# A change to a kernel

A Trainium2 kernel in Tile. Each change is traced through the code before it is run; then its result is given, and at the end why.

## The inputs

From the reference program:

~~~python
D_MODEL = 1024
BATCH = 1
SEQ = 128
DEPTH = 2
DEC_BATCH = 1
DEC_SEQ = 1024
PAST_LEN = 128
GRID_W = 64
HD = 64
SCALE = 1.0 / math.sqrt(HD)
BLK = 128
H_A = 8
KV_A = 2
G_A = H_A // KV_A
WINDOW = 128
D_A = H_A * HD
D_LRU = 512
LRU_BLOCKS = 8
LRU_BW = D_LRU // LRU_BLOCKS
CONV_W = 4
LRU_C = 8.0
H_C = 4
DV_C = 2 * HD
D_C = H_C * DV_C
N_BRANCH = 3
ROPE_BASE = 10000.0
ROPE_FREQS = HD // 4
EPS = 1e-6
SPLIT_SIZES = (D_A, KV_A * HD, KV_A * HD, D_A,
               D_LRU, D_LRU,
               H_C * 2 * HD, H_C * 2 * HD, D_C, D_C,
               N_BRANCH * D_MODEL)
IN_COLS = sum(SPLIT_SIZES)
kernel_name = "hybrid_dit_swa_rglru_diffattn_step"
~~~

The reference program's inputs, by name, type and shape:

~~~text
x_prompt: float32 [1, 128, 1024]
x_sample: float32 [1, 1024, 1024]
cache_a_k: float32 [1, 2, 128, 2, 64]
cache_a_v: float32 [1, 2, 128, 2, 64]
cache_c_k: float32 [1, 2, 128, 4, 2, 64]
cache_c_v: float32 [1, 2, 128, 4, 128]
state_lru: float32 [1, 2, 2, 512]
c: float32 [1, 1024]
c_ctx: float32 [1024]
norm_g: float32 [2, 1024]
mod_w: float32 [2, 1024, 3072]
mod_b: float32 [2, 3072]
w_in: float32 [2, 1024, 7424]
qn_a: float32 [2, 64]
kn_a: float32 [2, 64]
sink_a: float32 [2, 8]
conv_w: float32 [2, 4, 512]
conv_b: float32 [2, 512]
lru_wa: float32 [2, 2, 8, 64, 64]
lru_ba: float32 [2, 2, 512]
lru_wx: float32 [2, 2, 8, 64, 64]
lru_bx: float32 [2, 2, 512]
lru_lam: float32 [2, 2, 512]
qn_c: float32 [2, 64]
kn_c: float32 [2, 64]
lam_q1: float32 [2, 64]
lam_k1: float32 [2, 64]
lam_q2: float32 [2, 64]
lam_k2: float32 [2, 64]
subln_c: float32 [2, 128]
w_br_a: float32 [2, 512, 1024]
w_br_b: float32 [2, 512, 1024]
w_br_c: float32 [2, 512, 1024]
w_out: float32 [2, 1024, 1024]
~~~

## The kernel

This version passes the check below. Parts that the changes do not touch are left out, as marked.

~~~python
import math
from contextlib import ExitStack
import numpy as np
import concourse.bass as bass
import concourse.tile as tile
from concourse import mybir
from concourse._compat import with_exitstack
F32 = mybir.dt.float32
F32R = mybir.dt.float32r
I32 = mybir.dt.int32
AF = mybir.ActivationFunctionType
ALU = mybir.AluOpType
AX = mybir.AxisListType
DM = 1024
DEPTH = 2
NTOK = 1152
NT = 9
KT = 8
EPS = 1e-6
NEG = -1.0e30
HPO = 2000
TPO = 1500
MPO = 0
MPW = -1000
MPP = 1600
LPO = 2500
MLAG = 1
LAG2 = (7, 8)
MODN = (10, 13, 16, 19)
LRUN = (0, 2, 4, 5)
STO = 12
MODW = ((0, 1), (0, 4), (0, 7), (1, 1), (1, 4), (1, 7), (2, 1), (2, 4))
WUK = 1
XPOS = 1
XT = 'EDT'
XT3 = 'ET'
BGQ = (2, 2, 2, 3, 2, 1)
BG0 = (6, 2, 2, 1, 1, 0)
BGA = (3, 2, 2, 2, 2, 2)
RINGS = {"S": 26, "P": 7, "T": 2, "Q": 2, "W": 7, "D": 3, "E": 2, "cx": 1, "tab": 1}
CQA, CKA, CVA, CGA, CXB, CGB, CQC, CKC, CVC, CGC, CMG = (
    0, 512, 640, 768, 1280, 1792, 2304, 2816, 3328, 3840, 4352)
R_NG, R_MB, R_CW, R_CB, R_BA, R_BX, R_LM, R_ST, R_SL = 0, 8, 32, 48, 52, 60, 68, 76, 84
@with_exitstack
def hybrid_dit_kernel(ctx, tc, I, O):
    nc = tc.nc
    PSUM = bass.MemoryType.PSUM
    big = ctx.enter_context(tc.tile_pool(name="big", bufs=1))
    psp = ctx.enter_context(tc.tile_pool(name="ps", bufs=1, space=PSUM))
    drp = ctx.enter_context(tc.tile_pool(name="dr", bufs=1, space=bass.MemoryType.DRAM))
    PSB = {"s": 4, "t": 3, "o": 1}
    def ps(tag, *shape):
        return psp.tile([128] + list(shape), F32, tag=tag, name="ps_" + tag, bufs=PSB[tag])
    def tl(tag, *shape, bufs=1):
        return big.tile([128] + list(shape), F32, tag=tag, name=tag, bufs=bufs)
    def al(tag, name, *shape):
        return big.tile([128] + list(shape), F32, tag=tag, name=name, bufs=RINGS[tag])
    def r(ap):
        return ap.bitcast(F32R)
    def bc(ap, axis, n):
        sl = [slice(None)] * axis + [None]
        ap = ap[tuple(sl)]
        shp = list(ap.shape)
        shp[axis] = n
        return ap.to_broadcast(shp)
    V, A, Pq, T = nc.vector, nc.scalar, nc.gpsimd, nc.tensor
    def dma(out, in_):
        nc.sync.dma_start(out=out, in_=in_)
    def acopy(out, in_, scale=1.0):
        A.activation(out=out, in_=in_, func=AF.Copy, scale=scale)
    def tt(e, out, a, b, op):
        e.tensor_tensor(out=out, in0=a, in1=b, op=op)
    def ts(e, out, a, s1, op0, s2=None, op1=None):
        if op1 is None:
            e.tensor_scalar(out=out, in0=a, scalar1=s1, scalar2=None, op0=op0)
        else:
            e.tensor_scalar(out=out, in0=a, scalar1=s1, scalar2=s2, op0=op0, op1=op1)
    def stt(out, a, s, b, op0, op1):
        V.scalar_tensor_tensor(out=out, in0=a, scalar=s, in1=b, op0=op0, op1=op1)
    ident = tl("ident", 128)
    one = tl("one", 1)
    xres = drp.tile([NT, 128, DM], F32, name="xres")
    osp = [drp.tile([4, 128, NTOK], F32, name=f"osp{b}") for b in range(3)]
    xsp, gsp = (drp.tile([4, 128, NTOK], F32, name=n) for n in ("xsp", "gsp"))
    V.memset(one, 1.0)
    def rsqrt(x, n, scale, eps=None):
# ... lines 87 to 95 left out
        for _ in range(3):
# ... lines 97 to 99 left out
        return y
    def split(hi, lo, raw, eh="A", el="P"):
        if eh == "A":
            acopy(r(hi), raw)
        else:
            V.tensor_copy(r(hi), raw)
        tt(Pq if el == "P" else V, r(lo), raw, hi, ALU.subtract)
    def ws_load(wcols, kt):
        raw = al("W", "wsraw", kt, 128)
        wcols(raw)
        hi, lo = al("W", "wsh", kt, 128), al("W", "wsl", kt, 128)
        split(hi, lo, raw)
        return hi, lo
    def w_in_cols(l, c0):
        def f(lo):
            dma(lo, I["w_in"][l, :, c0:c0 + 128].rearrange("(k p) n -> p k n", p=128))
        return f
    def mm3(out, lh, ll, rh, rl, first, last):
        T.matmul(out=out, lhsT=r(lh), rhs=r(rh), start=first, stop=False)
        T.matmul(out=out, lhsT=r(lh), rhs=r(rl), start=False, stop=False)
        T.matmul(out=out, lhsT=r(ll), rhs=r(rh), start=False, stop=last)
    class Lay:
        pass
    def hchunk(L, c, k):
        return L.hh[k][:, 3 * c:3 * c + 3, :], L.hl[k][:, 3 * c:3 * c + 3, :]
    def ws_chunk(L, hi, lo, c):
        p = ps("s", 384)
        for k in range(KT):
            a, b = hchunk(L, c, k)
            mm3(p, hi[:, k, :], lo[:, k, :], a, b, k == 0, k == KT - 1)
        return p
    def ws_gemm(L, wcols, consume):
        hi, lo = ws_load(wcols, KT)
        for c in range(3):
            consume(c, ws_chunk(L, hi, lo, c))
    def layer_vectors(l):
        D = Ls[l].D = Lay()
# ... lines 137 to 159 left out
    def layer_scalars(D):
# ... lines 161 to 170 left out
        V.tensor_reduce(out=lamc[:, 0:2], in_=pr, axis=AX.X, op=ALU.add)
# ... lines 172 to 184 left out
        t0, t1, t2, t3 = (lnt[:, i, :] for i in range(4))
# ... lines 186 to 192 left out
        NS = 9
        ts(V, t3, t2, 1.0 / (2 * NS + 1), ALU.mult, 1.0 / (2 * NS - 1), ALU.add)
        for n in range(NS - 2, -1, -1):
            tt(V, t3, t3, t2, ALU.mult)
            ts(V, t3, t3, 1.0 / (2 * n + 1), ALU.add)
        tt(V, t3, t3, t1, ALU.mult)
        ts(V, t3, t3, 2.0, ALU.mult)
        ts(V, t0, lm, -1.0, ALU.mult, 0.0, ALU.max)
# ... lines 201 to 203 left out
    def silu_c():
# ... lines 205 to 207 left out
        dma(rows[8:16, :], I["c_ctx"].rearrange("(k n) -> k n", n=128))
        p = ps("t", 128)
        T.transpose(p, rows, ident)
        cv, th, sc = tl("cv", 2, 8), tl("thc", 2, 8), tl("sc", 8, 2)
        V.tensor_copy(cv.rearrange("p s k -> p (s k)"), p[:, 0:16])
# ... lines 213 to 215 left out
        return sc
    def mod_rows(D, b0, n):
        pr = ps("s", 128 * n)[0:2, :]
        for k0 in range(0, KT, 2):
            w = al("S", "modw", 2, 128 * n)
            dma(w, I["mod_w"][D.l, k0 * 128:(k0 + 2) * 128, b0 * 128:(b0 + n) * 128].rearrange("(k p) n -> p k n", p=128))
            for k in (k0, k0 + 1):
                T.matmul(out=pr, lhsT=sc[:, k, :], rhs=w[:, k - k0, :], start=(k == 0), stop=(k == KT - 1))
            if k < KT - 1:
                yield
        row = al("D", "mrow", 128 * n)[0:2, :]
        acopy(row, pr)
        p = ps("t", n, 2)
        for b in range(n):
            T.transpose(p[:, b, :], row[:, 128 * b:128 * b + 128], ident[0:2, 0:2])
        for s in range(2):
            tt(V, D.modt[:, b0:b0 + n, s], p[:, :, s], D.cols[:, R_MB + b0:R_MB + b0 + n], ALU.add)
        yield
    def mod_chunk(D, b0, n, tag):
        acc = al(tag, "macc", 2, 128 * n)
        m = 3 if tag == "S" else 2
        for k0 in range(0, KT, m):
            k1 = min(k0 + m, KT)
            w = al(tag, "modw", k1 - k0, 128 * n)
            dma(w, I["mod_w"][D.l, k0 * 128:k1 * 128, b0 * 128:(b0 + n) * 128].rearrange("(k p) n -> p k n", p=128))
            for k in range(k0, k1):
                for s in range(2):
                    c = sc[:, k, s:s + 1]
                    if k == 0:
                        ts(V, acc[:, s, :], w[:, k - k0, :], c, ALU.mult)
                    else:
                        stt(acc[:, s, :], w[:, k - k0, :], c, acc[:, s, :], ALU.mult, ALU.add)
        with tc.high_priority(offset=MPP):
            p = ps("t", n, 2)
            for b in range(n):
                for s in range(2):
                    T.matmul(out=p[:, b, s:s + 1], lhsT=acc[:, s, b * 128:(b + 1) * 128], rhs=one,
                             start=True, stop=True)
            for s in range(2):
                tt(V, D.modt[:, b0:b0 + n, s], p[:, :, s], D.cols[:, R_MB + b0:R_MB + b0 + n], ALU.add)
    def mod_gs(D, k0, k1):
        for s in range(2):
            stt(D.gs[:, s, k0:k1], D.modt[:, 8 + k0:8 + k1, s], 1.0, D.cols[:, R_NG + k0:R_NG + k1],
                ALU.add, ALU.mult)
    def alloc_h(L):
        hs = [al("S", "h", 9, 128) for _ in range(2 * KT)]
        L.hh, L.hl = hs[0::2], hs[1::2]
    def to_h(L, c, k, xn, tags):
        D = L.D
        p = ps(tags[k % len(tags)], 3, 128)
        for t in range(3):
            T.transpose(p[:, t, :], xn(t, k), ident)
        for (t0, t1, s) in (((0, 1, 1), (1, 3, 0)) if c == 0 else ((0, 3, 0),)):
            if k % 4 == 3:
                ts(V, p[:, t0:t1, :], p[:, t0:t1, :], D.gs[:, s, k:k + 1], ALU.mult, D.modt[:, k, s:s + 1], ALU.add)
            else:
                A.activation(out=p[:, t0:t1, :], in_=p[:, t0:t1, :], func=AF.Identity,
                             scale=D.gs[:, s, k:k + 1], bias=D.modt[:, k, s:s + 1])
        a, b = hchunk(L, c, k)
        split(a, b, p, "A", "V")
    def load_unit_consts(L):
        l = L.l
        tab = tl("tab", 20, 64)
        L.cos, L.sin, L.gain = tab[:, 0:8], tab[:, 8:16], tab[:, 16:20]
        dma(L.cos, I["ropecos"].rearrange("(i p) n -> p i n", p=128))
        dma(L.sin, I["ropesin"].rearrange("(i p) n -> p i n", p=128))
        for i, nm in enumerate(("qn_c", "kn_c", "qn_a", "kn_a")):
            dma(L.gain[:, i, :], I[nm][l:l + 1, :].to_broadcast([128, 64]))
    def load_wu(L, groups, early=False):
        src = I["w_in"][L.l].rearrange("(k p) n -> p k n", p=128)
        raws, w = [], []
        def conv(raw):
            m = raw.shape[1]
            hi, lo = al("W", "uwh", m, 384), al("W", "uwl", m, 384)
            split(hi, lo, raw, "A", "P")
            return [(hi[:, j, :], lo[:, j, :]) for j in range(m)]
        for k0 in (0, 3, 6):
            m = min(3, KT - k0)
            raw = al("W", "wuraw", m, 384)
            for g, c0 in enumerate(groups):
                dma(raw[:, :, 128 * g:128 * g + 128], src[:, k0:k0 + m, c0:c0 + 128])
            raws.append(raw)
            if not early:
                w += conv(raws.pop())
        for raw in raws:
            w += conv(raw)
        return w
    def tok_gemm(L, i, w):
        p = ps("s", 384)
        for k in range(KT):
            mm3(p, L.hh[k][:, i, :], L.hl[k][:, i, :], w[k][0], w[k][1], k == 0, k == KT - 1)
        return p
    def qk_rows(L, i0, pss, gains, dsts, eng=None):
        Pe = eng or Pq
        nt, nh = len(pss), 2 * len(gains)
        raw, tmp = al("D", "qkraw", nt, nh, 64), al("D", "qktmp", nt, nh, 64)
        rs = tl("qkss", 12, bufs=2)[:, 0:nt * nh]
        f2 = lambda ap: ap.rearrange("p t h d -> p (t h) d")
        for t in range(nt):
            acopy(raw[:, t, :, :], pss[t][:, 0:64 * nh].rearrange("p (h d) -> p h d", d=64))
        A.activation(out=tmp, in_=raw, func=AF.Square)
        V.tensor_reduce(out=rs, in_=f2(tmp), axis=AX.X, op=ALU.add)
        y = rsqrt(rs, nt * nh, 1.0 / 64)
        tt(V, f2(raw), f2(raw), bc(y, 2, 64), ALU.mult)
        g0 = 0
        while g0 < len(gains):
            g1 = g0
            while g1 < len(gains) and gains[g1] == gains[g0]:
                g1 += 1
            hs = slice(2 * g0, 2 * g1)
            g = L.gain[:, gains[g0], :][:, None, None, :].to_broadcast([128, nt, 2 * (g1 - g0), 64])
            tt(Pe, raw[:, :, hs, :], raw[:, :, hs, :], g, ALU.mult)
            g0 = g1
        t0 = 1 if i0 == 0 else 0
        n = nt - t0
        b0 = i0 + t0 - 1
        ra = raw.rearrange("p t h (a s f) -> p t h a s f", a=2, s=2)
        ta = tmp.rearrange("p t h (a s f) -> p t h a s f", a=2, s=2)
        sa = L.sin.rearrange("p i (a s f) -> p i a s f", a=2, s=2)
        for t in range(t0, nt):
            for s in range(2):
                sinb = sa[:, i0 + t - 1, None, :, s, :].to_broadcast([128, nh, 2, 16])
                tt(Pe, ta[:, t, :, :, s, :], ra[:, t, :, :, 1 - s, :], sinb, ALU.mult)
        cosb = L.cos[:, b0:b0 + n, None, :].to_broadcast([128, n, nh, 64])
        tt(Pe, raw[:, t0:nt, :, :], raw[:, t0:nt, :, :], cosb, ALU.mult)
        for g, dst in enumerate(dsts):
            hs = slice(2 * g, 2 * g + 2)
            if dst is None:
                dst = raw[:, :, hs, :]
            elif t0:
                Pe.tensor_copy(dst[:, 0, :, :], raw[:, 0, hs, :])
            tt(Pe, dst[:, t0:nt, :, :], raw[:, t0:nt, hs, :], tmp[:, t0:nt, hs, :], ALU.add)
        return raw
    def put_k(d0, d1, p):
        lo, up = slice(0, 64), slice(64, 128)
        acopy(r(d0[lo]), p[lo])
        acopy(r(d1[up]), p[up])
        tt(V, r(d0[up]), p[lo], d0[lo], ALU.subtract)
        tt(V, r(d1[lo]), p[up], d1[up], ALU.subtract)
    def q_conv(src, nb):
        e = al("E", "qdup", nb, 2, 64)
        V.tensor_copy(e[:, :, 0, :], src)
        acopy(e[:, :, 1, :], src)
        q = al("Q", "qhl", 2, nb, 128)
        p = ps("t", nb, 128)
        for b in range(nb):
            T.transpose(p[:, b, :], e[:, b, :, :].rearrange("p s d -> p (s d)"), ident)
        acopy(r(q[:, 0]), p)
        tt(V, r(q[:, 1]), p, q[:, 0], ALU.subtract)
        return q
    def gate_silu(L, c0, put):
        gate = al("S", "gate", NTOK)
        def f(c, p):
            t = al("D", "gt", 384)
            A.activation(out=t, in_=p, func=AF.Tanh, scale=0.5)
            stt(gate[:, c * 384:(c + 1) * 384], t, 1.0, p, ALU.add, ALU.mult)
        hi, lo = ws_load(w_in_cols(L.l, c0), KT)
        put(gate)
        for c in range(3):
            f(c, ws_chunk(L, hi, lo, c))
            yield
    class Unit:
        pass
    def c_groups(h):
        return [CQC + 128 * h, CKC + 128 * h, CVC + 128 * h]
    def qkv_gemm(L, u, w, gains, okey, oval, eng=None):
        u.q, u.kr, u.vr = al("S", "uq", 9, 2, 64), al("S", "ukr", 9, 2, 64), al("S", "uvr", 9, 128)
        for i0 in range(0, 9, 3):
            pss = []
            for t in range(3):
                p = tok_gemm(L, i0 + t, w)
                acopy(u.vr[:, i0 + t, :], p[:, 256:384])
                pss.append(p)
                if t < 2:
                    yield
            ii = slice(i0, i0 + 3)
            qk_rows(L, i0, pss, gains, [u.q[:, ii, :, :], u.kr[:, ii, :, :]], eng)
            if i0 == 0:
                dma(okey, u.kr[:, 0, :, :])
                dma(oval, u.vr[:, 0, :])
            yield
    def k_conv(u, cache, kdst):
        kc = al("E", "kc", 128)
        dma(kc, cache)
        kt = lambda i: u.kr[:, i, :, :].rearrange("p h d -> p (h d)")
        for c in range(3):
            p = ps("t", 3, 128)
            for t in range(3):
                b = 3 * c + t
                T.transpose(p[:, t, :], kt(b + 1) if b < 8 else kc, ident)
            for d0, d1, s, n in kdst(3 * c, 3):
                put_k(d0, d1, p[:, s:s + n, :])
        p = ps("t", 128)
        T.transpose(p, kt(0), ident)
        u.x = al("cx", "xkv", 4, 128)
        u.xk = [u.x[:, 0], u.x[:, 1]]
        put_k(u.xk[0], u.xk[1], p)
    def v_conv(u, cache, pair=False):
        u.xv = [u.x[:, 2], u.x[:, 3]]
        u.v = [al("S", "uv", 9, 128) for _ in range(2)]
        vc = al("E", "vc", 128)
        dma(vc, cache)
        for dst, src in (([v[:, 0:8, :] for v in u.v], u.vr[:, 1:9, :]),
                         ([v[:, None, :] for v in u.xv], u.vr[:, 0:1, :]),
                         ([v[:, 8:9, :] for v in u.v], vc[:, None, :])):
            if pair:
                for m in range(2):
                    split(dst[m][:, :, 0:64], dst[m][:, :, 64:128], src[:, :, 64 * m:64 * m + 64], "V", "P")
            else:
                split(dst[0], dst[1], src, "V", "P")
    def c_kconv(L, u, h):
        u.k = [al("S", "ck", 9, 128) for _ in range(2)]
        k_conv(u, I["cache_c_k"][0, L.l, :, h, :, :].rearrange("t m d -> t (m d)"),
               lambda b0, n: [(u.k[0][:, b0:b0 + n, :], u.k[1][:, b0:b0 + n, :], 0, n)])
    def c_probs(L, u, i, q, t):
        sm = tl("csm", 16, bufs=3)
        mx = sm[:, 0:6].rearrange("p (a b) -> p a b", a=2)
        m, nm = sm[:, 6:8], sm[:, 8:10]
        l1, al_ = sm[:, 10:11], sm[:, 11:12]
        Ss = []
        for mp in range(2):
            S = al("P", "P", 1152)
            Ss.append(S)
            qh, ql = r(q[:, 0, 2 * t + mp, :]), r(q[:, 1, 2 * t + mp, :])
            for c in range(3 if i else 1):
                n = 384 if i else 128
                kk = r(u.k[mp][:, 3 * c:3 * c + 3, :] if i else u.xk[mp])
                p = ps("s", n)
                T.matmul(out=p, lhsT=qh, rhs=kk, start=True, stop=False)
                T.matmul(out=p, lhsT=ql, rhs=kk, start=False, stop=True)
                V.tensor_scalar(out=S[:, n * c:n * c + n], in0=p, scalar1=1.0, scalar2=NEG,
                                op0=ALU.mult, op1=ALU.max, accum_out=mx[:, mp, c:c + 1])
        n = 1152 if i else 128
        if i:
            V.tensor_reduce(out=m, in_=mx, axis=AX.X, op=ALU.max)
            ts(V, nm, m, -0.125, ALU.mult)
        else:
            ts(V, nm, mx[:, :, 0], -0.125, ALU.mult)
        l0 = u.l0[:, i:i + 1]
        for mp, acc in ((1, l1), (0, l0)):
            A.activation(out=Ss[mp][:, 0:n], in_=Ss[mp][:, 0:n], func=AF.Exp, scale=0.125,
                         bias=nm[:, mp:mp + 1], accum_out=acc)
        V.reciprocal(al_, l1)
        stt(al_, l0, L.D.lamc[:, 3:4], al_, ALU.mult, ALU.mult)
        stt(Ss[0][:, 0:n], Ss[1][:, 0:n], al_, Ss[0][:, 0:n], ALU.mult, ALU.add)
        return Ss[0]
    def c_pv(L, u, tiles, Ps):
        w = 128 * len(tiles)
        nb = 1 if tiles[0] == 0 else 9
        po = ps("o", w)
        for b0 in range(0, nb, 2):
            n = min(2, nb - b0)
            p = ps("t", n, w)
            for b in range(n):
                for j, Pm in enumerate(Ps):
                    T.transpose(p[:, b, j * 128:(j + 1) * 128], Pm[:, (b0 + b) * 128:(b0 + b + 1) * 128], ident)
            pt = al("T", "PT", 2, n, w)
            th, tlo = pt[:, 0], pt[:, 1]
            acopy(r(th), p)
            tt(V, r(tlo), p, th, ALU.subtract)
            for b in range(n):
                kb = b0 + b
                vh, vl = u.xv if nb == 1 else (u.v[0][:, kb, :], u.v[1][:, kb, :])
                mm3(po, vh, vl, th[:, b, :], tlo[:, b, :], kb == 0, kb == nb - 1)
        acopy(u.o[:, tiles[0] * 128:tiles[0] * 128 + w], po)
    def c_finish(L, u, h):
        sq = al("T", "sq", 1152)
        A.activation(out=sq, in_=u.o, func=AF.Square)
        p = ps("t", 9)
        for i in range(9):
            T.matmul(out=p[:, i:i + 1], lhsT=sq[:, i * 128:(i + 1) * 128], rhs=one, start=True, stop=True)
        e2 = tl("e2", 9)
        stt(e2, u.l0, EPS, u.l0, ALU.mult, ALU.mult)
        y = rsqrt(p, 9, 1.0 / 128, e2)
        for c in range(3):
            pb = ps("t", 3, 128)
            for t in range(3):
                i = 3 * c + t
                T.matmul(out=pb[:, t, :], lhsT=y[:, i:i + 1].to_broadcast([128, 128]), rhs=ident, start=True, stop=True)
            oc = u.o[:, c * 384:(c + 1) * 384].rearrange("p (t n) -> p t n", t=3)
            stt(oc, oc, L.D.sub1, pb, ALU.mult, ALU.mult)
            tt(Pq, u.o[:, c * 384:(c + 1) * 384], u.o[:, c * 384:(c + 1) * 384],
               u.gate[:, c * 384:(c + 1) * 384], ALU.mult)
        dma(osp[2][h], u.o)
    KROW = ((0, 1, 8, 2, 3, 8, 4, 5, 6), (5, 6, 7, 8))
    WIN = ((0, 0, 3, 2), (0, 0, 4, 0), (0, 1, 4, 0), (0, 3, 4, 0),
           (0, 4, 4, 0), (0, 5, 4, 4), (1, 0, 4, 5), (1, 1, 3, 0))
    def a_kconv(L):
        l, u = L.l, L.ua
        t1 = [al("S", "ak", 9, 128) for _ in range(2)]
        t2 = al("S", "ak2", 2, 4, 128)
        u.k = [(t1[kv], t2[:, kv]) for kv in range(2)]
        def kdst(b0, n):
            out = []
            for row in range(2):
                pos = 0
                while pos < len(KROW[row]):
                    b = KROW[row][pos]
                    if not b0 <= b < b0 + n:
                        pos += 1
                        continue
                    m = 1
                    while b + m < b0 + n and KROW[row][pos + m:pos + m + 1] == (b + m,):
                        m += 1
                    out.append((u.k[0][row][:, pos:pos + m, :], u.k[1][row][:, pos:pos + m, :], b - b0, m))
                    pos += m
            return out
        k_conv(u, I["cache_a_k"][0, l].rearrange("t m d -> t (m d)"), kdst)
    def a_gemm2(L):
        u, w = L.ua, L.wu2
        u.qs = [u.q] + [al("S", "aq", 9, 2, 64) for _ in range(3)]
        for i0 in range(0, 9, 2):
            n = min(2, 9 - i0)
            pss = []
            for t in range(n):
                pss.append(tok_gemm(L, i0 + t, w))
                if t < n - 1:
                    yield
            qk_rows(L, i0, pss, (2, 2, 2), [u.qs[g][:, i0:i0 + n, :, :] for g in (1, 2, 3)])
            yield
    def a_probs(L, g, tiles, q):
        u = L.ua
        kv, nt = g // 2, len(tiles)
        sm = tl("asm", 5, 4, bufs=3)
        mx, nm, ls, es, rc = (sm[:, j, 0:2 * nt] for j in range(5))
        Ps = []
        for t, i in enumerate(tiles):
            nb, m0 = 1, None
            if i:
                row, k0, nb, m0 = WIN[i - 1]
            n = nb * 128
            S2 = al("P", "PA", 2, 512)
            for j in range(2):
                b = 2 * t + j
                S = S2[:, j, 0:n]
                Ps.append(S)
                p = ps("s", n)
                kk = r(u.k[kv][row][:, k0:k0 + nb, :] if i else u.xk[kv])
                T.matmul(out=p, lhsT=r(q[:, 0, b, :]), rhs=kk, start=True, stop=False)
                T.matmul(out=p, lhsT=r(q[:, 1, b, :]), rhs=kk, start=False, stop=True)
                if m0 is None:
                    V.tensor_scalar(out=S, in0=p, scalar1=1.0, scalar2=NEG, op0=ALU.mult, op1=ALU.max,
                                    accum_out=mx[:, b:b + 1])
                else:
                    V.tensor_tensor_reduce(out=S, in0=p, in1=L.mask[:, m0:m0 + nb, :].rearrange("p a b -> p (a b)"),
                                           op0=ALU.add, op1=ALU.max, scale=1.0, scalar=NEG, accum_out=mx[:, b:b + 1])
        two = lambda ap: ap[:, 2 * g:2 * g + 2][:, None, :].to_broadcast([128, nt, 2])
        tj = lambda ap: ap.rearrange("p (t j) -> p t j", j=2)
        tt(V, tj(mx), tj(mx), two(L.D.sink8), ALU.max)
        ts(V, nm, mx, -0.125, ALU.mult)
        tt(V, tj(es), tj(nm), two(L.D.sink), ALU.add)
        A.activation(out=es, in_=es, func=AF.Exp)
        for b, S in enumerate(Ps):
            A.activation(out=S, in_=S, func=AF.Exp, scale=0.125, bias=nm[:, b:b + 1], accum_out=ls[:, b:b + 1])
        tt(V, ls, ls, es, ALU.add)
        V.reciprocal(rc, ls)
        for b, S in enumerate(Ps):
            if b < 2:
                acopy(S, S, scale=rc[:, b:b + 1])
            else:
                ts(V, S, S, rc[:, b:b + 1], ALU.mult)
        return Ps
    def a_pv(L, g, tiles, Ps, Oa):
        u = L.ua
        kv, nt = g // 2, len(tiles)
        po = ps("o", nt, 2, 128)
        for t, i in enumerate(tiles):
            if i == 0:
                vs = [u.xv[kv]]
            else:
                row, k0, nb, m0 = WIN[i - 1]
                vs = [u.v[kv][:, b, :] for b in KROW[row][k0:k0 + nb]]
            for b0 in range(0, len(vs), 2):
                n = min(2, len(vs) - b0)
                p = ps("t", n, 256)
                for b in range(n):
                    for j in range(2):
                        T.transpose(p[:, b, 128 * j:128 * j + 128],
                                    Ps[2 * t + j][:, (b0 + b) * 128:(b0 + b + 1) * 128], ident)
                pt = al("T", "PT", 2, n, 256)
                th, tlo = pt[:, 0], pt[:, 1]
                acopy(r(th), p)
                tt(V, r(tlo), p, th, ALU.subtract)
                for b in range(n):
                    kb = b0 + b
                    for k, x in enumerate((th, tlo)):
                        T.matmul(out=po[:, t, :, :], lhsT=r(vs[kb]), rhs=r(x[:, b, :]), start=kb + k == 0,
                                 stop=k == 1 and kb == len(vs) - 1)
        i = tiles[0]
        for j in range(2):
            h0, h1 = slice(64 * j, 64 * j + 64), slice(64 - 64 * j, 128 - 64 * j)
            oj = Oa[h0, i * 128:(i + nt) * 128].rearrange("p (t n) -> p t n", t=nt)
            acopy(oj, po[h1, :, j, :], scale=0.5)
            stt(oj, po[h0, :, j, :], 0.5, oj, ALU.mult, ALU.add)
    def a_finish(L, g, Oa):
        for c in range(3):
            s = slice(384 * c, 384 * c + 384)
            tt(Pq, Oa[:, s], Oa[:, s], L.gates[g][:, s], ALU.mult)
        dma(osp[0][g], Oa)
    GR = ((0,), (1, 2), (3, 4), (5, 6), (7, 8))
    def unit_phase(L):
# ... lines 617 to 620 left out
        def flush():
            nonlocal pend, done
            d, done = done, None
            if pend:
                pend()
                pend = None
            if d:
                d()
        def start(h):
            u = Unit()
            if h < 4:
                L.units.append(u)
                return qkv_gemm(L, u, L.wu, (0, 1), O["nck"][0, l, :, h, :, :], O["ncv"][0, l, :, h, :],
                                V if h == 0 else None)
            L.ua = u
            return qkv_gemm(L, u, L.wu, (2, 3), O["nak"][0, l], O["nav"][0, l].rearrange("t v d -> t (v d)"))
        def background():
            for h in range(4):
                L.wu = load_wu(L, c_groups(h + 1) if h < 3 else a_groups)
                yield from start(h + 1)
                yield from gate_silu(L, CGC + 128 * h, lambda gate, u=L.units[h]: setattr(u, "gate", gate))
            L.wu2 = load_wu(L, [CQA + 128, CQA + 256, CQA + 384])
            yield from a_gemm2(L)
            for g in range(4):
                yield from gate_silu(L, CGA + 128 * g, L.gates.append)
                if g:
                    yield from lru_x(L, g - 1)
            yield from lru_x(L, 3)
        def step(n):
            for _ in range(n):
                next(bg, None)
        def fg(f, *args):
            with tc.high_priority(offset=HPO):
                return f(*args)
        for _ in start(0):
            pass
        bg = background()
        step(BG0[0])
        fg(c_kconv, L, L.units[0], 0)
        for h in range(4):
            u = L.units[h]
            u.l0 = tl("l0", 9, bufs=2)
            qn = BGQ if h else BG0
            if h:
                step(qn[0])
            fg(v_conv, u, I["cache_c_v"][0, l, :, h, :])
            for g, tiles in enumerate(GR):
                n = len(tiles)
                q = fg(q_conv, u.q[:, tiles[0]:tiles[0] + n, :, :].rearrange("p t m d -> p (t m) d"), 2 * n)
                Ps = [fg(c_probs, L, u, tiles[0], q, 0)]
                fg(flush)
                if n == 2:
                    Ps.append(fg(c_probs, L, u, tiles[1], q, 1))
                def pend(u=u, tiles=tiles, Ps=Ps, h=h, g=g):
                    if g == 0:
                        u.o = al("P", "O", 1152)
                    c_pv(L, u, tiles, Ps)
                    if g == 4:
                        nonlocal done
                        done = lambda: c_finish(L, u, h)
                step(qn[g + 1])
            if h < 3:
                fg(c_kconv, L, L.units[h + 1], h + 1)
            else:
                fg(a_kconv, L)
        u = L.ua
        fg(v_conv, u, I["cache_a_v"][0, l].rearrange("t v d -> t (v d)"), True)
        fg(flush)
        L.mask = al("P", "mask", 9, 128)
        dma(L.mask, I["mask"].rearrange("p (a b) -> p a b", a=9))
        step(BGA[0])
        for g in range(4):
            for n, tiles in enumerate(GR):
                i, m = tiles[0], len(tiles)
                q = fg(q_conv, (u.qs[g] if g else u.q)[:, i:i + m, :, :].rearrange("p t h d -> p (t h) d"), 2 * m)
                Ps = fg(a_probs, L, g, tiles, q)
                fg(flush)
                def pend(g=g, n=n, tiles=tiles, Ps=Ps):
                    if n == 0:
                        L.Oa = al("P", "Oa", 1152)
                    a_pv(L, g, tiles, Ps, L.Oa)
                    if n == 4:
                        nonlocal done
                        done = lambda o=L.Oa: a_finish(L, g, o)
                step(BGA[n + 1])
        fg(flush)
        fg(flush)
        for _ in bg:
            pass
    def lru_x(L, ct):
        def fx(c, p):
            t = al("D", "xt", 384)
            acopy(t, p)
            dma(xsp[ct][:, 384 * c:384 * c + 384], t)
        def fg(c, p):
            d = al("D", "gxt", 2, 384)
            t, g = d[:, 0], d[:, 1]
            A.activation(out=t, in_=p, func=AF.Tanh, scale=0.5)
            stt(g, t, 1.0, p, ALU.add, ALU.mult)
            dma(gsp[ct][:, 384 * c:384 * c + 384], g)
        for f, c0 in ((fx, CXB), (fg, CGB)):
            hi, lo = ws_load(w_in_cols(L.l, c0 + 128 * ct), KT)
            for c in range(3):
                f(c, ws_chunk(L, hi, lo, c))
                yield
    def lru(L, ct):
# ... lines 727 to 733 left out
        V.memset(wr, 0.0)
        for k, nm in enumerate(("lru_wa", "lru_wx")):
            for b in range(2):
                s = slice(64 * b, 64 * b + 64)
                dma(wr[s, 2 * k:2 * k + 2, s], I[nm][l, :, 2 * ct + b, :, :].rearrange("d c e -> c d e"))
        split(wh, wl, wr)
        cw = lambda j: cols[:, R_CW + 4 * j + ct:R_CW + 4 * j + ct + 1]
        u = al("T", "lu", NTOK)
        ts(V, u, x, cw(2), ALU.mult, cols[:, R_CB + ct:R_CB + ct + 1], ALU.add)
        for j in (0, 1, 3):
            for (a0, a1) in ((0, 128), (128, NTOK)):
                t0, t1 = (a0, a1 - 1) if j == 3 else (a0 + 2 - j, a1)
                stt(u[:, t0:t1], x[:, t0 + j - 2:t1 + j - 2], cw(j), u[:, t0:t1], ALU.mult, ALU.add)
        ra = [al("P", "lr", NTOK) for _ in range(2)]
        ri = [al("P", "li", NTOK), al("S", "li", NTOK)]
        for c in range(3):
            s = slice(384 * c, 384 * c + 384)
            uhl = al("D", "luhl", 2, 384)
            split(uhl[:, 0, :], uhl[:, 1, :], u[:, s])
            for d in range(2):
                for k, (dst, hb) in enumerate(((ra, D.hba), (ri, D.hbx))):
                    p = ps("t", 384)
                    m = 2 * k + d
                    mm3(p, wh[:, m, :], wl[:, m, :], uhl[:, 0, :], uhl[:, 1, :], True, True)
                    A.activation(out=dst[d][:, s], in_=p, func=AF.Tanh, scale=0.5,
                                 bias=hb[:, 4 * d + ct:4 * d + ct + 1])
                stt(ri[d][:, s], ri[d][:, s], 1.0, u[:, s], ALU.add, ALU.mult)
        av = []
        for d in range(2):
            kc, nk = D.kcol[:, 4 * d + ct:4 * d + ct + 1], D.nkcol[:, 4 * d + ct:4 * d + ct + 1]
            a = al("T", "la", NTOK)
            av.append(a)
            A.activation(out=a, in_=ra[d], func=AF.Exp, scale=nk, bias=nk)
            A.activation(out=ra[d], in_=ra[d], func=AF.Tanh, scale=kc, bias=kc)
        for d in range(2):
            for c in range(2):
                s = slice(576 * c, 576 * c + 576)
                t = al("D", "lt2", 576)
                A.activation(out=t, in_=av[d][:, s], func=AF.Square)
# ... lines 773 to 775 left out
        for d in range(2):
# ... lines 777 to 779 left out
            for (a0, a1, ini) in ((0, 128, 0.0), (128, NTOK, st)):
                if d == 0:
                    s = slice(a0, a1)
                else:
                    s = slice(a1 - 1, a0 - 1 if a0 else None, -1)
                V.tensor_tensor_scan(out=ra[d][:, s], data0=a[:, s], data1=ri[d][:, s], initial=ini,
                                     op0=ALU.mult, op1=ALU.add)
# ... lines 787 to 790 left out
        for c in range(3):
            s = slice(384 * c, 384 * c + 384)
            g = al("D", "lg", 384)
            dma(g, gsp[ct][:, s])
            stt(res[:, s], res[:, s], 0.5, g, ALU.mult, ALU.mult)
        dma(osp[1][ct], res)
    def state_out(L):
        p = ps("t", 128)
        T.transpose(p[0:8, :], L.D.fin, ident)
        so = al("D", "so", 128)
        V.tensor_copy(so[0:8, :], p[0:8, :])
        dma(O["nst"][0, L.l].rearrange("d (k n) -> (d k) n", n=128), so[0:8, :])
    OTAG = {2: "SSSSSSSS", 0: "PPTTSSSS", 1: "SSSSSSSS"}
    def load_o(L, br):
        out = []
        for k in range(4):
            hi, lo = al(OTAG[br][2 * k], "oh", NTOK), al(OTAG[br][2 * k + 1], "ol", NTOK)
            out.append((hi, lo))
            dma(lo, osp[br][k])
            acopy(r(hi), lo)
            tt(V if k % 2 else Pq, r(lo), lo, hi, ALU.subtract)
        return out
    def wbr_cols(l, br, j):
        nm = ("w_br_a", "w_br_b", "w_br_c")[br]
        cs = slice(j * 128, (j + 1) * 128)
        def f(lo):
            dma(lo, I[nm][l, :, cs].rearrange("(k p) n -> p k n", p=128))
        return f
    YTAG = ["P", "P", "P", "P", "S", "Q", "Q", "tab"]
    def tail_merge(L, br, j, c, mw, m):
        p = ws_chunk(L, mw[0], mw[1], c)
        A.activation(out=m, in_=p, func=AF.Tanh, scale=0.5)
    def tail_branch(L, order, j, c, ohl, wb, m):
        p2 = ps("s", 384)
        cs = slice(c * 384, (c + 1) * 384)
        for k in range(4):
            mm3(p2, wb[:, 0, k, :], wb[:, 1, k, :], ohl[k][0][:, cs], ohl[k][1][:, cs], k == 0, k == 3)
        yj = L.yr[j][:, cs]
        if order == 0:
            stt(yj, m, 1.0, p2, ALU.add, ALU.mult)
        else:
            stt(p2, m, 1.0, p2, ALU.add, ALU.mult)
            tt(V, yj, yj, p2, ALU.add)
    def wbr_load(L, br, j):
        raw = al("W", "wbraw", 4, 128)
        wbr_cols(L.l, br, j)(raw)
        wb = al("W", "wb", 2, 4, 128)
        split(wb[:, 0], wb[:, 1], raw)
        return wb
    MTAG = ("E", "E", "cx")
    def tail_step(L, br, order, j, o, lag):
        mw = ws_load(w_in_cols(L.l, CMG + 1024 * br + 128 * j), KT)
        wb = wbr_load(L, br, j)
        if order == 0:
            L.yr.append(al(YTAG[j], "yr", NTOK))
        for c in range(3):
            m = al(MTAG[c], "mg", 384)
            tail_merge(L, br, j, c, mw, m)
            def branch(c=c, m=m):
                tail_branch(L, order, j, c, o[br], wb, m)
# ... lines 851 to 853 left out
    def y_split(L, j, c):
        if c == 0:
            th, tlo = {5: "SP", 6: "PP", 7: "QQ"}.get(j, "SS")
            L.y.append((al(th, "yh", NTOK), al(tlo, "yl", NTOK)))
        yh, yl = L.y[j]
        s = slice(384 * c, 384 * c + 384)
        split(yh[:, s], yl[:, s], L.yr[j][:, s], "A", "P" if (j + c) % 3 == 0 and j < 6 else "V")
# ... lines 861 to 875 left out
    def gate_rows(D, q4, dst):
        for s in range(2):
            p = ps("t", 2, 128)
            for k in range(2):
                T.matmul(out=p[:, k, :], lhsT=D.modt[:, 16 + 2 * q4 + k, s:s + 1].to_broadcast([128, 128]),
                         rhs=ident, start=True, stop=True)
            acopy(dst[:, s, :], p.rearrange("p k n -> p (k n)"), scale=0.5)
    def x_in(l, i):
        if l:
            return xres[i]
        return I["x_prompt"][0] if i == 0 else I["x_sample"][0, (i - 1) * 128:i * 128, :]
    def load_wo(L, q4, tag):
        w = []
        for k0 in (0, 4):
            raw = al("W", "woraw", 4, 256)
            dma(raw, I["w_out"][L.l, k0 * 128:(k0 + 4) * 128, q4 * 256:(q4 + 1) * 256]
                .rearrange("(k p) n -> p k n", p=128))
            hi, lo = al(tag, "woh", 4, 256), al(tag, "wol", 4, 256)
            split(hi, lo, raw, "V", "P")
            w += [(hi[:, j, :], lo[:, j, :]) for j in range(4)]
        return w
# ... lines 897 to 956 left out
                        def xn(t, k, xas=xas, xl=xl):
                            if k < 6:
                                return xas[t][:, k * 128:(k + 1) * 128]
                            return xl[:, t, (k - 6) * 128:(k - 5) * 128]
# ... lines 961 to 963 left out
    for l in range(DEPTH):
        L = Lay()
# ... lines 966 to 968 left out
    def drive(*gens):
        for g in gens:
            next(g, None)
    L = Ls[0]
# ... lines 973 to 977 left out
    def load_x(i):
        xs[i] = al("S", "x0", 1024)
        dma(xs[i], x_in(0, i))
    xq = al("T", "xsq", 1024)
    def norm_x(c):
        ss = tl("ssq0", 4, bufs=3)
        for t in range(3):
            A.activation(out=xq, in_=xs[3 * c + t], func=AF.Square, accum_out=ss[:, t:t + 1])
        y = rsqrt(ss[:, 0:3], 3, 1.0 / DM)
        for t in range(3):
            ts(V, xs[3 * c + t], xs[3 * c + t], y[:, t:t + 1], ALU.mult)
    for n, b0 in enumerate((0, 8, 4, 12)):
        g = mod_rows(L.D, b0, 4)
        for _ in range(3):
            drive(vec, g)
        for _ in vec:
# ... lines 994 to 1013 left out
    for l in range(DEPTH):
        L = Ls[l]
# ... lines 1016 to 1050 left out
_INS = ['x_prompt', 'x_sample', 'cache_a_k', 'cache_a_v', 'cache_c_k', 'cache_c_v', 'state_lru',
# ... lines 1052 to 1054 left out
_OUTS = [('yp', (1, 128, 1024)), ('ys', (1, 1024, 1024)), ('nak', (1, 2, 128, 2, 64)), ('nav', (1, 2, 128, 2, 64)),
         ('nck', (1, 2, 128, 4, 2, 64)), ('ncv', (1, 2, 128, 4, 128)), ('nst', (1, 2, 2, 512))]
def _consts():
    f = np.float32
    T = 1024
    row = np.repeat(np.arange(T // 64), 64).astype(f)
    col = np.tile(np.arange(64), T // 64).astype(f)
# ... lines 1062 to 1073 left out
def kernel(**inputs):
# ... lines 1075 to 1077 left out
    arrays, I, Od = {}, {}, {}
    src = {n: np.ascontiguousarray(inputs[n]) for n in _INS}
    src.update(_consts())
    for name, a in src.items():
        arrays[f"in_{name}_dram"] = a
        I[name] = nc.dram_tensor(f"in_{name}_dram", a.shape, mybir.dt.from_np(a.dtype), kind="ExternalInput").ap()
    for i, (name, shape) in enumerate(_OUTS):
        Od[name] = nc.dram_tensor(f"out_{i}_dram", shape, F32, kind="ExternalOutput").ap()
# ... lines 1086 to 1090 left out
~~~

## The check

Each version is built for the chip and then run in the instruction-level simulator with its race detector on. The run must end, and the outputs must be finite and agree with the reference within bounds. A version can fail by a data race, a semaphore race, a deadlock, NaN or inf, wrong values, a read of memory that it has not written, or a refusal by the build. The simulator fills memory that was never written with NaN and refuses most reads of bytes that still belong to an earlier tile. Tile gives a tile its slot at its first write; tiles of one tag take their slots in the order in which the code first writes them, while other ready work may be reordered; a deadlock over slots is found when the kernel is built.

## Change 1, to the kernel above

~~~diff
--- before.py
+++ after.py
@@ -346,23 +346,22 @@
                 Pe.tensor_copy(dst[:, 0, :, :], raw[:, 0, hs, :])
             tt(Pe, dst[:, t0:nt, :, :], raw[:, t0:nt, hs, :], tmp[:, t0:nt, hs, :], ALU.add)
         return raw
-    def put_k(d0, d1, p):
-        lo, up = slice(0, 64), slice(64, 128)
-        acopy(r(d0[lo]), p[lo])
-        acopy(r(d1[up]), p[up])
-        tt(V, r(d0[up]), p[lo], d0[lo], ALU.subtract)
-        tt(V, r(d1[lo]), p[up], d1[up], ALU.subtract)
-    def q_conv(src, nb):
-        e = al("E", "qdup", nb, 2, 64)
-        V.tensor_copy(e[:, :, 0, :], src)
-        acopy(e[:, :, 1, :], src)
-        q = al("Q", "qhl", 2, nb, 128)
-        p = ps("t", nb, 128)
-        for b in range(nb):
-            T.transpose(p[:, b, :], e[:, b, :, :].rearrange("p s d -> p (s d)"), ident)
+    def put_k(hi, lo, p):
+        acopy(r(hi), p)
+        tt(V, r(lo), p, hi, ALU.subtract)
+    def q_conv(src, nt):
+        q = al("E", "qhl", 2, nt, 128)
+        p = ps("t", nt, 128)
+        for b in range(nt):
+            T.transpose(p[:, b, :], src[:, b, :, :].rearrange("p s d -> p (s d)"), ident)
         acopy(r(q[:, 0]), p)
         tt(V, r(q[:, 1]), p, q[:, 0], ALU.subtract)
         return q
+    HALF = (slice(0, 64), slice(64, 128))
+    def qk_pair(pp, q, t, kh, kl):
+        for n, (qi, k) in enumerate(((0, kh), (0, kl), (1, kh))):
+            for hf, out in zip(HALF, pp):
+                T.matmul(out=out, lhsT=r(q[hf, qi, t, :]), rhs=r(k[hf]), start=n == 0, stop=n == 2)
     def gate_silu(L, c0, put):
         gate = al("S", "gate", NTOK)
         def f(c, p):
@@ -394,24 +393,15 @@
                 dma(okey, u.kr[:, 0, :, :])
                 dma(oval, u.vr[:, 0, :])
             yield
-    def k_conv(u, cache, kdst):
+    def k_conv(u, cache, runs, put):
         kc = al("E", "kc", 128)
         dma(kc, cache)
-        kt = lambda i: u.kr[:, i, :, :].rearrange("p h d -> p (h d)")
-        for c in range(3):
-            p = ps("t", 3, 128)
-            for t in range(3):
-                b = 3 * c + t
-                T.transpose(p[:, t, :], kt(b + 1) if b < 8 else kc, ident)
-            for d0, d1, s, n in kdst(3 * c, 3):
-                put_k(d0, d1, p[:, s:s + n, :])
-        p = ps("t", 128)
-        T.transpose(p, kt(0), ident)
-        u.x = al("cx", "xkv", 4, 128)
-        u.xk = [u.x[:, 0], u.x[:, 1]]
-        put_k(u.xk[0], u.xk[1], p)
+        for n, blocks in enumerate(runs):
+            p = ps("t", len(blocks), 128)
+            for t, b in enumerate(blocks):
+                T.transpose(p[:, t, :], kc if b == 8 else u.kr[:, (b + 1) % 10, :, :].rearrange("p h d -> p (h d)"), ident)
+            put(n, p)
     def v_conv(u, cache, pair=False):
-        u.xv = [u.x[:, 2], u.x[:, 3]]
         u.v = [al("S", "uv", 9, 128) for _ in range(2)]
         vc = al("E", "vc", 128)
         dma(vc, cache)
@@ -425,25 +415,26 @@
                 split(dst[0], dst[1], src, "V", "P")
     def c_kconv(L, u, h):
         u.k = [al("S", "ck", 9, 128) for _ in range(2)]
+        x = al("cx", "xkv", 5, 128)
+        u.xk, u.xv = (x[:, 0], x[:, 1]), (x[:, 2], x[:, 3])
+        def put(n, p):
+            hi, lo = [k[:, 3 * n:3 * n + 3, :] for k in u.k] if n < 3 else [k[:, None, :] for k in u.xk]
+            put_k(hi, lo, p)
         k_conv(u, I["cache_c_k"][0, L.l, :, h, :, :].rearrange("t m d -> t (m d)"),
-               lambda b0, n: [(u.k[0][:, b0:b0 + n, :], u.k[1][:, b0:b0 + n, :], 0, n)])
+               ((0, 1, 2), (3, 4, 5), (6, 7, 8), (9,)), put)
     def c_probs(L, u, i, q, t):
         sm = tl("csm", 16, bufs=3)
         mx = sm[:, 0:6].rearrange("p (a b) -> p a b", a=2)
         m, nm = sm[:, 6:8], sm[:, 8:10]
         l1, al_ = sm[:, 10:11], sm[:, 11:12]
-        Ss = []
-        for mp in range(2):
-            S = al("P", "P", 1152)
-            Ss.append(S)
-            qh, ql = r(q[:, 0, 2 * t + mp, :]), r(q[:, 1, 2 * t + mp, :])
-            for c in range(3 if i else 1):
-                n = 384 if i else 128
-                kk = r(u.k[mp][:, 3 * c:3 * c + 3, :] if i else u.xk[mp])
-                p = ps("s", n)
-                T.matmul(out=p, lhsT=qh, rhs=kk, start=True, stop=False)
-                T.matmul(out=p, lhsT=ql, rhs=kk, start=False, stop=True)
-                V.tensor_scalar(out=S[:, n * c:n * c + n], in0=p, scalar1=1.0, scalar2=NEG,
+        Ss = [al("P", "P", 1152) for _ in range(2)]
+        for c in range(3 if i else 1):
+            n = 384 if i else 128
+            kh, kl = (u.k[0][:, 3 * c:3 * c + 3, :], u.k[1][:, 3 * c:3 * c + 3, :]) if i else u.xk
+            pp = [ps("s", n) for _ in range(2)]
+            qk_pair(pp, q, t, kh, kl)
+            for mp in range(2):
+                V.tensor_scalar(out=Ss[mp][:, n * c:n * c + n], in0=pp[mp], scalar1=1.0, scalar2=NEG,
                                 op0=ALU.mult, op1=ALU.max, accum_out=mx[:, mp, c:c + 1])
         n = 1152 if i else 128
         if i:
@@ -497,30 +488,28 @@
             tt(Pq, u.o[:, c * 384:(c + 1) * 384], u.o[:, c * 384:(c + 1) * 384],
                u.gate[:, c * 384:(c + 1) * 384], ALU.mult)
         dma(osp[2][h], u.o)
-    KROW = ((0, 1, 8, 2, 3, 8, 4, 5, 6), (5, 6, 7, 8))
-    WIN = ((0, 0, 3, 2), (0, 0, 4, 0), (0, 1, 4, 0), (0, 3, 4, 0),
-           (0, 4, 4, 0), (0, 5, 4, 4), (1, 0, 4, 5), (1, 1, 3, 0))
+    KROW = ((0, 1, 8, 2, 3, 8, 4, 5, 6), (7, 8))
+    WIN = ((((0, 0, 3),), 2), (((0, 0, 4),), 0), (((0, 1, 4),), 0), (((0, 3, 4),), 0),
+           (((0, 4, 4),), 0), (((0, 5, 4),), 4), (((0, 7, 2), (1, 0, 2)), 5), (((0, 8, 1), (1, 0, 2)), 0))
     def a_kconv(L):
         l, u = L.l, L.ua
-        t1 = [al("S", "ak", 9, 128) for _ in range(2)]
-        t2 = al("S", "ak2", 2, 4, 128)
-        u.k = [(t1[kv], t2[:, kv]) for kv in range(2)]
-        def kdst(b0, n):
-            out = []
-            for row in range(2):
-                pos = 0
-                while pos < len(KROW[row]):
-                    b = KROW[row][pos]
-                    if not b0 <= b < b0 + n:
-                        pos += 1
-                        continue
-                    m = 1
-                    while b + m < b0 + n and KROW[row][pos + m:pos + m + 1] == (b + m,):
-                        m += 1
-                    out.append((u.k[0][row][:, pos:pos + m, :], u.k[1][row][:, pos:pos + m, :], b - b0, m))
-                    pos += m
-            return out
-        k_conv(u, I["cache_a_k"][0, l].rearrange("t m d -> t (m d)"), kdst)
+        t1 = [[al(tag, "ak", 9, 128) for _ in range(2)] for tag in "QS"]
+        t2 = al("S", "ak2", 9, 128)
+        x = al("cx", "xkv", 5, 128)
+        u.k = [(t1[kv], [t2[:, 4 * kv + 2 * j:4 * kv + 2 * j + 2, :] for j in range(2)]) for kv in range(2)]
+        u.xk = [(x[:, 2 * kv], x[:, 2 * kv + 1]) for kv in range(2)]
+        u.xv = [x[:, 4], t2[:, 8]]
+        def put(n, p):
+            for kv in range(2):
+                if n < 3:
+                    hi, lo = [k[:, 3 * n:3 * n + 3, :] for k in u.k[kv][0]]
+                else:
+                    hi, lo = u.k[kv][1] if n == 3 else [k[:, None, :] for k in u.xk[kv]]
+                for hf in HALF:
+                    acopy(r(hi[hf]), p[HALF[kv]])
+                    tt(V, r(lo[hf]), p[HALF[kv]], hi[HALF[kv]], ALU.subtract)
+        k_conv(u, I["cache_a_k"][0, l].rearrange("t m d -> t (m d)"),
+               [KROW[0][3 * n:3 * n + 3] for n in range(3)] + [KROW[1], (9,)], put)
     def a_gemm2(L):
         u, w = L.ua, L.wu2
         u.qs = [u.q] + [al("S", "aq", 9, 2, 64) for _ in range(3)]
@@ -540,19 +529,20 @@
         mx, nm, ls, es, rc = (sm[:, j, 0:2 * nt] for j in range(5))
         Ps = []
         for t, i in enumerate(tiles):
-            nb, m0 = 1, None
-            if i:
-                row, k0, nb, m0 = WIN[i - 1]
+            win, m0 = WIN[i - 1] if i else (None, None)
+            nb = sum(w[2] for w in win) if i else 1
             n = nb * 128
             S2 = al("P", "PA", 2, 512)
-            for j in range(2):
+            pp = [ps("s", n) for _ in range(2)]
+            o = 0
+            for row, k0, m in win or ((0, 0, 1),):
+                kh, kl = [x[:, k0:k0 + m, :] for x in u.k[kv][row]] if i else u.xk[kv]
+                qk_pair([p[:, o:o + 128 * m] for p in pp], q, t, kh, kl)
+                o += 128 * m
+            for j, p in enumerate(pp):
                 b = 2 * t + j
                 S = S2[:, j, 0:n]
                 Ps.append(S)
-                p = ps("s", n)
-                kk = r(u.k[kv][row][:, k0:k0 + nb, :] if i else u.xk[kv])
-                T.matmul(out=p, lhsT=r(q[:, 0, b, :]), rhs=kk, start=True, stop=False)
-                T.matmul(out=p, lhsT=r(q[:, 1, b, :]), rhs=kk, start=False, stop=True)
                 if m0 is None:
                     V.tensor_scalar(out=S, in0=p, scalar1=1.0, scalar2=NEG, op0=ALU.mult, op1=ALU.max,
                                     accum_out=mx[:, b:b + 1])
@@ -583,8 +573,7 @@
             if i == 0:
                 vs = [u.xv[kv]]
             else:
-                row, k0, nb, m0 = WIN[i - 1]
-                vs = [u.v[kv][:, b, :] for b in KROW[row][k0:k0 + nb]]
+                vs = [u.v[kv][:, b, :] for row, k0, m in WIN[i - 1][0] for b in KROW[row][k0:k0 + m]]
             for b0 in range(0, len(vs), 2):
                 n = min(2, len(vs) - b0)
                 p = ps("t", n, 256)
@@ -666,7 +655,7 @@
             fg(v_conv, u, I["cache_c_v"][0, l, :, h, :])
             for g, tiles in enumerate(GR):
                 n = len(tiles)
-                q = fg(q_conv, u.q[:, tiles[0]:tiles[0] + n, :, :].rearrange("p t m d -> p (t m) d"), 2 * n)
+                q = fg(q_conv, u.q[:, tiles[0]:tiles[0] + n, :, :], n)
                 Ps = [fg(c_probs, L, u, tiles[0], q, 0)]
                 fg(flush)
                 if n == 2:
@@ -692,7 +681,7 @@
         for g in range(4):
             for n, tiles in enumerate(GR):
                 i, m = tiles[0], len(tiles)
-                q = fg(q_conv, (u.qs[g] if g else u.q)[:, i:i + m, :, :].rearrange("p t h d -> p (t h) d"), 2 * m)
+                q = fg(q_conv, (u.qs[g] if g else u.q)[:, i:i + m, :, :], m)
                 Ps = fg(a_probs, L, g, tiles, q)
                 fg(flush)
                 def pend(g=g, n=n, tiles=tiles, Ps=Ps):
~~~

### Trace

1. The diff, hunk by hunk.
   - `put_k(hi, lo, p)`: two full-height writes replace four half-height writes.
   - `q_conv`: `qdup` goes; `qhl` moves from tag "Q" to "E", shape `2, nt, 128`. `HALF` and `qk_pair` are new: K=64 matmuls in partition halves 0-63 and 64-127.
   - `k_conv`: takes `runs` and `put`; index `(b + 1) % 10`. `u.x` is removed.
   - `v_conv`: no longer sets `u.xv`.
   - `c_kconv`: makes the "cx" tile (now 5×128), `u.xk`, `u.xv` and `put`.
   - `c_probs`: two PSUM "s" tiles per chunk.
   - `KROW`, `WIN`: lists of windows; row 1 shrinks to blocks 7, 8.
   - `a_kconv`: `ak` pair on "Q", pair on "S", `ak2` 9×128, new `put`.
   - `a_probs`, `a_pv`: follow the new `WIN`.
   - The two `q_conv` calls: pass tiles rather than heads.

2. `put_k` for the C units. `acopy(r(hi), p)` writes all 128 partitions, then `tt(V, r(lo), p, hi, ALU.subtract)` reads the same bytes. One operand is in PSUM and one in SBUF, both starting at partition 0. `c_kconv.put` uses `k[:, 3 * n:3 * n + 3, :]` for n = 0, 1, 2, and `k[:, None, :]` of `u.xk` for n = 3, matching `p` of 3 blocks and of 1. Every `hi` byte that is read is written one line earlier.

3. `q_conv`. For two tiles `src` is [128, 2, 2, 64]; the transpose of `src[:, b, :, :]` puts map 0 in partitions 0-63 and map 1 in 64-127. `qhl` takes 2·2·128 = 512 floats, the same as the old `qdup` of 4·2·64, so slots of "E" do not grow. Index `q[hf, qi, t, :]` has t below nt in both callers.

4. `qk_pair`. Do two row tiles share a PSUM bank? `pp = [ps("s", n) for _ in range(2)]` gives each half its own tile, and PSUM tiles are padded to a bank. The Trainium skill's PSUM page warns that different row tiles may not write one bank at once; here the lower half goes only to `pp[0]` and the upper only to `pp[1]`. Reuse of a bank goes through the reader's release. The products are qh·kh, qh·kl, ql·kh, with `start=n == 0`, `stop=n == 2`. No conflict arises here.

5. Window 6, `((0, 7, 2), (1, 0, 2))`: columns 0:256 form one finished group, then a second group starts on 256:512 of the same bank. Does the second start spoil the first sum? The PSUM page says the first matmul's flag clears bits and leaves the data; the first group already had its stop. The sum stands. Blocks: row 0 positions 7, 8 are 5, 6, and row 1 is 7, 8, giving 5, 6, 7, 8 as before. Window 7 gives 6, 7, 8, as before.

6. Slots of "s": 4. `qkv_gemm` holds `pss` across yields, at most two, since the third is followed by `qk_rows` with no yield between. Two held plus a pair makes four, and each pair is released by its own `V.tensor_scalar`. Allocation does not stick. "Q" now receives two `ak` tiles per layer; `yr` of 1152 floats already set that slot size. "S" still takes three tiles in `a_kconv`. "cx" grows by 512 bytes for one slot.

7. `k_conv` indices: b = 0 maps to `kr` 1, b = 7 to 8, b = 9 to `10 % 10 = 0`, and b = 8 uses `kc`. The A runs are (0,1,8), (2,3,8), (4,5,6), (7,8), (9,). All are in bounds.

8. `a_kconv.put`, run by hand. `p` holds kv head 0 in partitions 0-63 and head 1 in 64-127. The loop is
   `for hf in HALF:` / `acopy(r(hi[hf]), p[HALF[kv]])` / `tt(V, r(lo[hf]), p[HALF[kv]], hi[HALF[kv]], ALU.subtract)`.
   - n = 0, kv = 0, hf = 0-63: `hi[0:64]` is written, then `hi[0:64]` is read. Good.
   - n = 0, kv = 0, hf = 64-127: `hi[64:128]` is written, and the read is again `hi[0:64]`. Good.
   - n = 0, kv = 1, hf = 0-63: `hi[0:64]` is written from `p[64:128]`, but the subtract reads `hi[HALF[1]]`, that is `hi[64:128]`.
   - n = 0, kv = 1, hf = 64-127: only now is `hi[64:128]` written.

9. Does any earlier line write `hi[64:128]` for kv = 1? The tile is `t1[1][0]`, a new `al("S", "ak", 9, 128)`; its first write is the `acopy` to partitions 0-63 just traced. No memset or DMA touches it. Later n use other columns (3:6, 6:9), `ak2` and `xkv`, and each repeats the same order. So the subtract reads bytes that this tile has not written: they hold an earlier "S" tile's data or nothing. Tracking adds no dependency on the later `acopy`, since that write follows the read in the code; it can only be ordered after the read. Every schedule meets it.

10. Operands there: the subtract has one SBUF and one PSUM input, both starting at 64, and output at 0; starting an output at another partition half occurs also in `a_pv`'s `acopy(oj, po[h1, :, j, :], scale=0.5)`. `HALF` is defined before `a_kconv` in the same function. No build refusal shows.

11. Remaining: `u.xv = [x[:, 4], t2[:, 8]]` is written by `v_conv` before `a_pv` reads it; K uses only `t2` 0 to 7. `a_pv` takes `WIN[i - 1][0]` and forms the same block list. `unit_phase` is partly left out; its printed lines call `a_kconv` after the last C head.

12. Weighing: the C path traces clean. The A path reads the upper half of `hi` for kv head 1 before its write, certainly, in the first layer's first run. If the stale read were let through, the `lo` lower half would be wrong values, but the simulator refuses such a read first. The forecast is a failure by a read of unwritten or foreign bytes.

Verdict before the run: it reads memory that it has not written, or goes out of bounds (chance of passing: 3 in 100).

### Result

The version read memory that it had not written, or went out of bounds.

~~~text
RuntimeError: Attempt to read data for sbuf tensor ak_5568 (id: 486) accessed memory that's potentially conflicting with
  - gate_4134 (line 57, id: 369)
~~~

## Trying a fix

Steps 8 and 9 found it: for kv = 1 the first subtract reads `hi[64:128]` before its `acopy`. The message shows the read on `ak_5568` (id 486), over bytes last owned by `gate_4134` (id 369), also tag "S". Both copies must precede the subtracts.

~~~diff
--- before.py
+++ after.py
@@ -508,4 +508,5 @@
                 for hf in HALF:
                     acopy(r(hi[hf]), p[HALF[kv]])
+                for hf in HALF:
                     tt(V, r(lo[hf]), p[HALF[kv]], hi[HALF[kv]], ALU.subtract)
         k_conv(u, I["cache_a_k"][0, l].rearrange("t m d -> t (m d)"),
~~~

Both halves of `hi` are written in code before either subtract, so `hi[HALF[kv]]` is always filled and Tile makes the read wait for it. Both inputs still start at one partition, and no tile, slot or byte is added. The remaining risk is a second fault hidden behind the first, in the A windows, the moved "Q" tiles or the left-out tail; the printed A indices agree, so a pass is likely. Chance of passing: 88 in 100.

The patched version passed the check.

The run confirms that the read of unwritten bytes is gone and that no fault hidden behind it fails the check; the patched version was not run on a chip. The patch cures the fault and gives up no part of the change. "Both copies must precede the subtracts" asks too much: only the copy to `HALF[kv]` has to, and for kv = 0 it already did. The printed code shows no other place to mend.

## Why change 1 failed

The rule that decides the case is stated by the check: bytes must be written before they are read, and most reads of bytes that still belong to an earlier tile are refused. Before the change `put_k` kept it: `acopy` filled `d0[lo]` and `d1[up]`, and the subtracts read just those halves. A chip, not run, would be harmed by the code's own arithmetic: `lo[0:64]` would be the key minus old data, and `qk_pair` multiplies it into the scores.

The trace in hindsight. Steps 8 and 9 decided it, and they hold.

Step 6 is false in one place: "each pair is released by its own `V.tensor_scalar`". In `a_probs` all eight entries of `WIN` carry a mask index, so for i > 0 the reader is `V.tensor_tensor_reduce`; its count of two held plus two, against four slots, stands.

On the doubts closed in steps 4, 5 and 10 (bank sharing, the split window, partition offsets), the patched version passed the check with those lines unchanged, apart from the place of the subtract. Nothing decisive rested on left-out lines.

To carry over. When a conversion loop writes a tile half by half but reads back a half picked by another index, run each value of that index through the first trip and check that the half read is already written.
